# Sync-engine load schedule for the gate tiles in the output-projection phase (`back`)

A Trainium2 kernel in raw Bass, reviewed for correctness before it was run.

## The reference

~~~python
import jax, jax.numpy as jnp
from jax import lax
import numpy as np
D_MODEL = 1024
BATCH = 1
SEQ = 1024
DEPTH = 1
DEC_BATCH = 1
DEC_SEQ = 32
PAST_LEN = 256
CHUNK = 64
N_META = 16
A_HEADS = 8
A_KV_HEADS = 2
A_GROUP = A_HEADS // A_KV_HEADS
A_HEAD_DIM = 64
A_Q = A_HEADS * A_HEAD_DIM
A_KV = A_KV_HEADS * A_HEAD_DIM
IDX_HEADS = 8
IDX_DIM = 64
IDX_Q = IDX_HEADS * IDX_DIM
TOPK_MAX = 256
Q_BLOCK = 128
B_HEADS = 4
B_KEY_DIM = 128
B_VAL_DIM = 128
B_KW = B_HEADS * B_KEY_DIM
B_WIDTH = B_HEADS * B_VAL_DIM
REC_BLOCK = 16
D_FF = 2816
ALPHA = (2.0 * DEPTH) ** 0.25
BETA = (8.0 * DEPTH) ** -0.25
LN_EPS = 1e-5
RMS_EPS = 1e-6
NEG_INF = -1e30
IN_SPLIT = (A_Q, A_KV, A_KV, IDX_Q, IDX_DIM, IDX_HEADS, B_KW, B_KW, B_WIDTH, B_WIDTH, D_MODEL, D_MODEL)
IN_TOTAL = A_Q + 2 * A_KV + IDX_Q + IDX_DIM + IDX_HEADS + 2 * B_KW + 2 * B_WIDTH + 2 * D_MODEL
kernel_name = 'hybrid_dsa_hgrn2_streaming_step'
def layer_norm(x, g, b):
    xf = x.astype(jnp.float32)
    mu = jnp.mean(xf, -1, keepdims=True)
    var = jnp.mean(jnp.square(xf - mu), -1, keepdims=True)
    y = (xf - mu) * lax.rsqrt(var + LN_EPS)
    return (y * g.astype(jnp.float32) + b.astype(jnp.float32)).astype(x.dtype)
def swiglu(x, wg, wu, wd):
    return (jax.nn.silu(x @ wg) * (x @ wu)) @ wd
def ffn_step(h, g, b, wg, wu, wd):
    return layer_norm(ALPHA * h + 0.5 * swiglu(h, wg, wu, wd), g, b)
def alibi_slopes():
    return 2.0 ** (-8.0 * jnp.arange(1, A_HEADS + 1, dtype=jnp.float32) / A_HEADS)
def mixer_inputs(h, w_in, lb):
    B, T, _ = h.shape
    offs = np.cumsum(IN_SPLIT)[:-1].tolist()
    aq, ak, av, iq, ik, iw, bq, bf, bi, bg, ga, gb = jnp.split(h @ w_in, offs, axis=-1)
    att = (aq.reshape(B, T, A_HEADS, A_HEAD_DIM),
           ak.reshape(B, T, A_KV_HEADS, A_HEAD_DIM),
           av.reshape(B, T, A_KV_HEADS, A_HEAD_DIM),
           iq.reshape(B, T, IDX_HEADS, IDX_DIM),
           ik,
           iw * (IDX_HEADS ** -0.5))
    lbh = lb.reshape(B_HEADS, B_KEY_DIM).astype(jnp.float32)
    fx = bf.astype(jnp.float32).reshape(B, T, B_HEADS, B_KEY_DIM)
    logf = jnp.log(lbh + (1.0 - lbh) * jax.nn.sigmoid(fx))
    kk = (1.0 - lbh) * jax.nn.sigmoid(-fx)
    rq = jax.nn.silu(bq.astype(jnp.float32)).reshape(B, T, B_HEADS, B_KEY_DIM)
    rv = bi.astype(jnp.float32).reshape(B, T, B_HEADS, B_VAL_DIM)
    return att, (rq, kk, rv, logf), (bg, ga, gb)
def dsa_block(q, qi, wi, qpos, k, v, ki, kpos, topk, slopes):
    B, Q = q.shape[:2]
    qc = qpos // CHUNK
    kc = kpos // CHUNK
    logits = jnp.einsum('bqhd,bsd->bqhs', qi, ki).astype(jnp.float32) * (IDX_DIM ** -0.5)
    score = jnp.einsum('bqhs,bqh->bqs', jax.nn.relu(logits), wi.astype(jnp.float32))
    score = jnp.where((kc[None, :] <= qc[:, None])[None], score, -jnp.inf)
    _, idx = lax.top_k(score, topk)
    sel_pos = kpos[idx]
    valid = (sel_pos // CHUNK) <= qc[None, :, None]
    take = jax.vmap(lambda a, i: a[i])
    ks = take(k, idx)
    vs = take(v, idx)
    qg = q.reshape(B, Q, A_KV_HEADS, A_GROUP, A_HEAD_DIM)
    s = jnp.einsum('bqhgd,bqkhd->bqhgk', qg, ks).astype(jnp.float32) * (A_HEAD_DIM ** -0.5)
    dist = jnp.abs(qpos[None, :, None] - sel_pos).astype(jnp.float32)
    s = s - slopes.reshape(A_KV_HEADS, A_GROUP)[None, None, :, :, None] * dist[:, :, None, None, :]
    s = jnp.where(valid[:, :, None, None, :], s, NEG_INF)
    p = jax.nn.softmax(s, axis=-1).astype(vs.dtype)
    o = jnp.einsum('bqhgk,bqkhd->bqhgd', p, vs)
    return o.reshape(B, Q, A_Q)
def attend_prompt(q, qi, wi, k, v, ki):
    B, L = q.shape[:2]
    n_frames = L - N_META
    pos = jnp.arange(L, dtype=jnp.int32) - N_META
    topk = min(TOPK_MAX, n_frames // 4)
    slopes = alibi_slopes()
    o_meta = dsa_block(q[:, :N_META], qi[:, :N_META], wi[:, :N_META], pos[:N_META],
                       k, v, ki, pos, topk, slopes)
    nb = n_frames // Q_BLOCK
    def blk(a):
        return a[:, N_META:].reshape((B, nb, Q_BLOCK) + a.shape[2:]).swapaxes(0, 1)
    xs = (blk(q), blk(qi), blk(wi), pos[N_META:].reshape(nb, Q_BLOCK))
    o = lax.map(lambda t: dsa_block(t[0], t[1], t[2], t[3], k, v, ki, pos, topk, slopes), xs)
    o = o.swapaxes(0, 1).reshape(B, n_frames, A_Q)
    return jnp.concatenate([o_meta, o], axis=1)
def attend_sample(q, qi, wi, k, v, ki, cache_k, cache_v, cache_kidx):
    P = cache_k.shape[1]
    T = q.shape[1]
    K_all = jnp.concatenate([cache_k.astype(k.dtype), k], axis=1)
    V_all = jnp.concatenate([cache_v.astype(v.dtype), v], axis=1)
    KI_all = jnp.concatenate([cache_kidx.astype(ki.dtype), ki], axis=1)
    pos = jnp.arange(P + T, dtype=jnp.int32)
    topk = min(TOPK_MAX, (P + T) // 4)
    return dsa_block(q, qi, wi, pos[P:], K_all, V_all, KI_all, pos, topk, alibi_slopes())
def hgrn2_block(S, q, k, v, logf):
    T = q.shape[1]
    b = jnp.cumsum(logf, axis=1)
    causal = jnp.tril(jnp.ones((T, T), dtype=bool))
    diff = b[:, :, None] - b[:, None, :]
    decay = jnp.where(causal[None, :, :, None, None], jnp.exp(jnp.minimum(diff, 0.0)), 0.0)
    A = jnp.einsum('bthk,bshk,btshk->bhts', q, k, decay)
    o = jnp.einsum('bhts,bshv->bthv', A, v) + jnp.einsum('bthk,bhkv->bthv', q * jnp.exp(b), S)
    bT = b[:, -1]
    S_new = S * jnp.exp(bT)[..., None] + jnp.einsum('bshk,bshv->bhkv', k * jnp.exp(bT[:, None] - b), v)
    return S_new, o
def recur_prompt(q, k, v, logf):
    B, L = q.shape[:2]
    nb = L // REC_BLOCK
    def blk(a):
        return a.reshape((B, nb, REC_BLOCK) + a.shape[2:]).swapaxes(0, 1)
    S0 = jnp.zeros((B, B_HEADS, B_KEY_DIM, B_VAL_DIM), jnp.float32)
    def step(S, t):
        return hgrn2_block(S, t[0], t[1], t[2], t[3])
    S, o = lax.scan(step, S0, (blk(q), blk(k), blk(v), blk(logf)))
    return o.swapaxes(0, 1).reshape(B, L, B_HEADS, B_VAL_DIM), S
def mixer_output(h, oa, orec, gates, gn, wa, wb, wo, ln_g, ln_b):
    bg, ga, gb = gates
    B, T = h.shape[:2]
    on = orec * lax.rsqrt(jnp.mean(jnp.square(orec), -1, keepdims=True) + RMS_EPS) * gn.astype(jnp.float32)
    ob = on.reshape(B, T, B_WIDTH).astype(h.dtype) * jax.nn.silu(bg)
    mixed = (jax.nn.sigmoid(ga) * (oa @ wa) + jax.nn.sigmoid(gb) * (ob @ wb)) @ wo
    return layer_norm(ALPHA * h + mixed, ln_g, ln_b)
def setup_inputs(seed: int = 0) -> dict:
    key = jax.random.key(seed)
    ks = iter(jax.random.split(key, 64))
    def nrm(shape, scale=1.0):
        return jax.random.normal(next(ks), shape, jnp.float32) * scale
    din = D_MODEL ** -0.5
    in_scales = (din, din, din * BETA, din, din, din, din, din, din * BETA, din, din, din)
    w_in = jnp.concatenate([nrm((DEPTH, D_MODEL, n), s) for n, s in zip(IN_SPLIT, in_scales)], axis=-1)
    return {
        'x_prompt': nrm((BATCH, SEQ, D_MODEL)),
        'x_sample': nrm((DEC_BATCH, DEC_SEQ, D_MODEL)),
        'cache_k': nrm((DEPTH, DEC_BATCH, PAST_LEN, A_KV_HEADS, A_HEAD_DIM)),
        'cache_v': nrm((DEPTH, DEC_BATCH, PAST_LEN, A_KV_HEADS, A_HEAD_DIM), BETA),
        'cache_kidx': nrm((DEPTH, DEC_BATCH, PAST_LEN, IDX_DIM)),
        'state_hgrn': nrm((DEPTH, DEC_BATCH, B_HEADS, B_KEY_DIM, B_VAL_DIM), 0.5),
        'meta': nrm((N_META, D_MODEL)),
        'ln1_g': 1.0 + nrm((DEPTH, D_MODEL), 0.02),
        'ln1_b': nrm((DEPTH, D_MODEL), 0.02),
        'ffn1_wg': nrm((DEPTH, D_MODEL, D_FF), din),
        'ffn1_wu': nrm((DEPTH, D_MODEL, D_FF), din),
        'ffn1_wd': nrm((DEPTH, D_FF, D_MODEL), (D_FF ** -0.5) * BETA),
        'w_in': w_in,
        'lb_param': nrm((DEPTH + 1, B_KW), 0.1),
        'g_norm': 1.0 + nrm((DEPTH, B_HEADS, B_VAL_DIM), 0.02),
        'w_a_proj': nrm((DEPTH, A_Q, D_MODEL), (A_Q ** -0.5) * BETA),
        'w_b_proj': nrm((DEPTH, B_WIDTH, D_MODEL), (B_WIDTH ** -0.5) * BETA),
        'w_out': nrm((DEPTH, D_MODEL, D_MODEL), din * BETA),
        'ln2_g': 1.0 + nrm((DEPTH, D_MODEL), 0.02),
        'ln2_b': nrm((DEPTH, D_MODEL), 0.02),
        'ffn2_wg': nrm((DEPTH, D_MODEL, D_FF), din),
        'ffn2_wu': nrm((DEPTH, D_MODEL, D_FF), din),
        'ffn2_wd': nrm((DEPTH, D_FF, D_MODEL), (D_FF ** -0.5) * BETA),
        'ln3_g': 1.0 + nrm((DEPTH, D_MODEL), 0.02),
        'ln3_b': nrm((DEPTH, D_MODEL), 0.02),
    }
def reference(x_prompt, x_sample, cache_k, cache_v, cache_kidx, state_hgrn, meta,
              ln1_g, ln1_b, ffn1_wg, ffn1_wu, ffn1_wd, w_in, lb_param, g_norm,
              w_a_proj, w_b_proj, w_out, ln2_g, ln2_b, ffn2_wg, ffn2_wu, ffn2_wd, ln3_g, ln3_b):
    lb_all = jnp.cumsum(jax.nn.softmax(lb_param.astype(jnp.float32), axis=0), axis=0)
    Bp = x_prompt.shape[0]
    hp = jnp.concatenate([jnp.broadcast_to(meta.astype(x_prompt.dtype)[None], (Bp, N_META, meta.shape[-1])), x_prompt], axis=1)
    hs = x_sample
    kp_l, vp_l, kip_l, sp_l, ks_l, vs_l, kis_l, ss_l = [], [], [], [], [], [], [], []
    for l in range(DEPTH):
        hp = ffn_step(hp, ln1_g[l], ln1_b[l], ffn1_wg[l], ffn1_wu[l], ffn1_wd[l])
        (q, k, v, qi, ki, wi), rec, gates = mixer_inputs(hp, w_in[l], lb_all[l])
        oa = attend_prompt(q, qi, wi, k, v, ki)
        orec, Sp = recur_prompt(*rec)
        hp = mixer_output(hp, oa, orec, gates, g_norm[l], w_a_proj[l], w_b_proj[l], w_out[l], ln2_g[l], ln2_b[l])
        hp = ffn_step(hp, ln3_g[l], ln3_b[l], ffn2_wg[l], ffn2_wu[l], ffn2_wd[l])
        kp_l.append(k)
        vp_l.append(v)
        kip_l.append(ki)
        sp_l.append(Sp.astype(state_hgrn.dtype))
        hs = ffn_step(hs, ln1_g[l], ln1_b[l], ffn1_wg[l], ffn1_wu[l], ffn1_wd[l])
        (q, k, v, qi, ki, wi), rec, gates = mixer_inputs(hs, w_in[l], lb_all[l])
        oa = attend_sample(q, qi, wi, k, v, ki, cache_k[l], cache_v[l], cache_kidx[l])
        Ss, orec = hgrn2_block(state_hgrn[l].astype(jnp.float32), *rec)
        hs = mixer_output(hs, oa, orec, gates, g_norm[l], w_a_proj[l], w_b_proj[l], w_out[l], ln2_g[l], ln2_b[l])
        hs = ffn_step(hs, ln3_g[l], ln3_b[l], ffn2_wg[l], ffn2_wu[l], ffn2_wd[l])
        ks_l.append(k)
        vs_l.append(v)
        kis_l.append(ki)
        ss_l.append(Ss.astype(state_hgrn.dtype))
    y_prompt = hp[:, N_META:]
    return (y_prompt, hs, jnp.stack(kp_l), jnp.stack(vp_l), jnp.stack(kip_l), jnp.stack(sp_l),
            jnp.stack(ks_l), jnp.stack(vs_l), jnp.stack(kis_l), jnp.stack(ss_l))
_drawn_inputs = setup_inputs
def setup_inputs(seed=0):
    import zlib
    import numpy as np
    out = dict(_drawn_inputs(seed))
    spreads = {}
    factors = {'cache_k': 5.162,
     'cache_v': 3.524,
     'cache_kidx': 3.097,
     'state_hgrn': 3.796,
     'g_norm': 33.451,
     'ln2_g': 7.743,
     'ln2_b': 16.633,
     'ln3_g': 22.963,
     'ln3_b': 23.809}
    for name, (base, spread) in spreads.items():
        noise = np.random.default_rng([zlib.crc32(name.encode()), seed]).standard_normal(out[name].shape)
        drawn = base * np.exp(spread * noise) if base else spread * noise
        out[name] = __import__('jax').numpy.asarray(drawn.astype(out[name].dtype))
    for name, factor in factors.items():
        out[name] = (out[name] * factor).astype(out[name].dtype)
    return out
~~~

## The kernel before

This version passed the check below.

Parts that the change does not touch are left out, as marked.

~~~python
import math
from contextlib import ExitStack
import concourse.bass as bass
from concourse import mybir
F32 = mybir.dt.float32
F32R = mybir.dt.float32r
BF16 = mybir.dt.bfloat16
I32 = mybir.dt.int32
ALU = mybir.AluOpType
ACT = mybir.ActivationFunctionType
AX = mybir.AxisListType
P = 128
D = 1024
KD = D // P
N_META, SEQ, DEC, PAST = 16, 1024, 32, 256
LP = N_META + SEQ
T = LP + DEC
FF = 2816
NF = FF // P
GROUPS = NF // 2
CW = 384
CHUNKS = [(0, 384), (384, 384), (768, 304)]
TT = [(t * P, min(P, T - t * P)) for t in range((T + P - 1) // P)]
ALPHA = 2.0 ** 0.25
LN_EPS, RMS_EPS = 1e-5, 1e-6
HEADS, DH = 8, 64
QB = 128
NB = SEQ // QB
TOPK = 256
TOPK_S = (PAST + DEC) // 4
NS = PAST + DEC
BH, DK = 4, 128
RB = 80
NRB = LP // RB
FAR = 1e30
LOW = -3.0e38
C_AQ, C_AK, C_AV, C_IQ, C_IK, C_IW, C_BQ, C_BF, C_BI, C_BG, C_GA, C_GB = (
# ... lines 38 to 49 left out
BASE = 16512
class Core:
    IDENT, Y, H_HI, H_LO = 0, 512, 34816, 69120
    UP_RAW, UP_HI, UP_LO, DN_RAW, DN_HI, DN_LO = 103424, 119808, 136192, 152576, 160768, 168960
    HID_HI, HID_LO, GATE, PROD, NORM, SPARE, END = 177152, 185728, 194304, 197376, 200448, 210304, 212832
# ... lines 55 to 57 left out
    def sem(self, name):
        self.sems.append(self.nc.alloc_semaphore(name=name))
# ... lines 60 to 66 left out
    def ps(self, stack, name, shape):
        return stack.enter_context(self.nc.psum_tensor(name, shape, F32))
# ... lines 69 to 88 left out
class Load:
    SLOT = [0, 1, 0, 1, 0, 1, 0, 0, 0]
    BEFORE = {2: 0, 3: 1, 4: 2, 5: 3, 6: 4, 7: 6, 8: 7}
# ... lines 92 to 226 left out
class Ffn:
    BY_TILE = [(3 * j + n, j, n) for j in range(2) for n in range(3)]
    BY_CHUNK = [(2 * n + j, j, n) for n in range(3) for j in range(2)]
    LAST = GROUPS - 1
# ... lines 231 to 388 left out
def front(c, block, dram, st):
# ... lines 390 to 392 left out
    L = f.LAST
# ... lines 394 to 506 left out
class LastNorm:
    PAIR = [2, 2, 2, 0, 1, 2, 0, 1, 2]
    BEFORE = {1: 0, 2: 1, 5: 2, 6: 3, 7: 4, 8: 5}
    NT = len(TT)
    ROWS = 4
    def __init__(self, c, dram, name):
# ... lines 513 to 518 left out
        NT = self.NT
# ... lines 520 to 529 left out
    def stored(self, tile):
        R = self.ROWS
# ... lines 532 to 535 left out
    def stores(self, sp):
        R = self.ROWS
# ... lines 538 to 570 left out
    def normalise(self, act, t):
        n = TT[t][1]
        R = self.ROWS
# ... lines 574 to 611 left out
QCOLS = DEC + SEQ
QUERY_COLS = [(0, LP, DEC), (DEC, N_META, SEQ)]
# ... lines 614 to 635 left out
class Projection:
    FIRST = 4
    def __init__(self, c, name, w, tiles, ps):
# ... lines 639 to 649 left out
        F = self.FIRST
# ... lines 651 to 694 left out
SCORE_AT, SCORE_COLS = score_columns()
SPILLED = [(col, j, func) for col, m, func in ((C_BI, 4, ACT.Copy), (C_BG, 4, ACT.Silu), (C_GA, 8, ACT.Sigmoid),
                                               (C_GB, 8, ACT.Sigmoid)) for j in range(m)]
SP_BI, SP_BG, SP_GA, SP_GB = 0, 4, 8, 16
def index_and_project(c, block, dram, st, f, norm):
# ... lines 700 to 703 left out
    NI = len(tiles)
# ... lines 705 to 708 left out
    NK = len(tiles)
    tiles += [[(col + P * j, P, 0)] for col, j, _ in SPILLED]
    NTL = len(tiles)
# ... lines 712 to 748 left out
    EARLY = 9
# ... lines 750 to 1042 left out
LOOK = 2
PACE = 1.22
# ... lines 1045 to 1072 left out
def mixers(c, dram):
    nc = c.nc
    NT = len(TT)
# ... lines 1076 to 1085 left out
    NRT = NRB + 1
# ... lines 1087 to 1103 left out
    with ExitStack() as st:
# ... lines 1105 to 1154 left out
        NQ = len(quarters)
# ... lines 1156 to 1409 left out
                        act.activation(g[:], g[:], ACT.Exp).then_inc(g_done, 1)
                    elif what in "kv":
                        t0, w = token_span(n)
                        act.wait_ge(turned, 2 * n + (1 if what == "k" else 2))
                        if n >= 2:
                            act.wait_ge(st_mm, n - 1)
                            act.wait_ge(out_mm, n - 1)
                        dst, done = (rk_tok, ktok_done) if what == "k" else (rv_tok, vtok_done)
                        act.activation(dst[0:w, n % 2, :], ps_kv[0:w, :], ACT.Copy).then_inc(done, 1)
                    elif what == "n":
                        for i, (t0, w) in enumerate(CHUNKS):
                            act.wait_ge(r_mm, 3 * n + i + 1)
                            if n >= 1:
                                act.wait_ge(on_done, 3 * n + i - 2)
                            act.activation(rms[:, i, 0:w], ps_n[i][:, 0:w], ACT.Sqrt, bias=eps[:]).then_inc(rms_done, 1)
            @block.vector
            def _(dve):
                dve.wait_ge(lb_in, 32)
                dve.tensor_tensor(lbp[:, 2, :], lbp[:, 0, :], lbp[:, 1, :], ALU.subtract).then_inc(diff_done, 1)
                for m, (src, dst, rows) in enumerate(prep):
                    dve.wait_ge(kv_mm, m + 1)
                    dve.tensor_copy(dst, ps_t[m % 2][0:rows, 0:P]).then_inc(kv_done, 1)
                dve.tensor_copy(ks_t[:, PAST:NS], c.ak[:, LP:T]).then_inc(kv_done, 1)
                def stack_rests(b):
                    q0, m = blocks[b][0:2]
                    for g_ in range(2):
                        q = c.aq[halves[g_], :, q0:q0 + m]
                        dve.wait_ge(qhi_done, 2 * b + g_ + 1)
                        dve.tensor_tensor(q, q, stack[halves[g_], b % 2, 4 * g_:4 * g_ + 4, 0:m].bitcast(F32),
                                          ALU.subtract).then_inc(qlo_done, 1)
                    for g_ in range(2):
                        dve.wait_ge(qlo_done, 2 * b + g_ + 1)
                        dve.tensor_copy(stack[halves[1 - g_], b % 2, 4 * g_:4 * g_ + 4, 0:m],
                                        c.aq[halves[g_], :, q0:q0 + m]).then_inc(crossed, 1)
                def key_rests(x, src, hi, lo):
                    for g_ in range(2):
                        here, there = halves[g_], halves[1 - g_]
                        dve.wait_ge(khi_done, 2 * x + g_ + 1)
                        dve.tensor_tensor(lo[here, g_, :], src[here], hi[here, g_, :].bitcast(F32), ALU.subtract).then_inc(klo_done, 1)
                        dve.tensor_copy(hi[there, g_, :], hi[here, g_, :]).then_inc(k_crossed, 1)
                        dve.wait_ge(klo_done, 2 * x + g_ + 1)
                        dve.tensor_copy(lo[there, g_, :], lo[here, g_, :]).then_inc(k_crossed, 1)
                stack_rests(0)
                key_rests(0, c.ak[:, 0:LP], k_hi, k_lo)
                dve.wait_ge(sig_done, 1)
                dve.tensor_scalar(rest[:], lb[:], -1.0, 1.0, ALU.mult, ALU.add).then_inc(rest_done, 1)
                dve.wait_ge(rest_done, 1)
                dve.wait_ge(cst, 7)
                def sums(h):
                    base = 7 * h
                    dve.wait_ge(sig_done, 2 + h)
                    dve.tensor_scalar(kk[:, h, :], kk[:, h, :], rest[:, h:h + 1], None, ALU.mult).then_inc(d, 1)
                    dve.wait_ge(ln_done, h + 1)
                    dve.tensor_tensor_scan(fx[:, h, :], keep[:], fx[:, h, :], 0.0, ALU.mult, ALU.add).then_inc(d, 1)
                    dve.wait_ge(d, base + 2)
                    rows = per_block(fx[:, h, :])
                    for out, a, b in ((b_mid, RB // 2, LP + DEC // 2), (b_end, RB - 1, T - 1)):
                        dve.tensor_copy(out[:, h, 0:NRB], rows[:, :, a]).then_inc(d, 1)
                        dve.tensor_copy(out[:, h, NRB:NRT], fx[:, h, b:b + 1]).then_inc(d, 1)
                    dve.wait_ge(d, base + 6)
                    dve.tensor_scalar(fx[:, h, LP:T], fx[:, h, LP:T], b_mid[:, h, NRB:NRT], None, ALU.subtract).then_inc(d, 1)
                    dve.wait_ge(d, base + 7)
                    dve.tensor_tensor(rows, rows, b_mid[:, h, 0:NRB].unsqueeze(2).broadcast_to([P, NRB, RB]),
                                      ALU.subtract).then_inc(scanned, 1)
                    if h == BH - 1:
                        base = 7 * BH
                        dve.tensor_tensor(g[:, :, 0:NRT], b_end[:], b_mid[:], ALU.subtract).then_inc(d, 1)
                        dve.tensor_copy(g[:, :, NRT:NRT + 1], b_mid[:, :, NRB:NRT]).then_inc(d, 1)
                        dve.wait_ge(d, base + 2)
                        dve.tensor_tensor(g[:, :, 0:NRB - 1], g[:, :, 0:NRB - 1], b_mid[:, :, 1:NRB], ALU.add).then_inc(d, 1)
                        dve.wait_ge(d, base + 3)
                        dve.memset(state[:, 0], 0.0).then_inc(g_done, 1)
                def peaks(n):
                    b, h = units[n]
                    q0, m, keys, _, far = blocks[b]
                    parts = pieces(keys)
                    if n > LOOK:
                        dve.wait_ge(t_mm, turn_at["T", n - LOOK - 1] + ((keys_tiles(n - LOOK - 1) + 3) // 4))
                    if n >= 2:
                        dve.wait_ge(bias_done, n - 1)
                    for i, (k0, w) in enumerate(parts):
                        x = piece_at[n] + i
                        dve.wait_ge(s_mm, x + 1)
                        dve.tensor_tensor_reduce(prob[0:m, n % (LOOK + 1), k0:k0 + w], ps_s[x % 2][0:m, 0:w], far[:, k0:k0 + w], 1.0,
                                                 -3.0e38, ALU.subtract, ALU.max, peak[0:m, n % 2, i:i + 1]).then_inc(peak_done, 1)
                    dve.wait_ge(peak_done, piece_at[n] + len(parts))
                    if n >= 2:
                        dve.wait_ge(exp_done, n - 1)
                    dve.tensor_scalar(peak_s[0:m, n % 2, 0:len(parts)], peak[0:m, n % 2, 0:len(parts)], -2.0 ** -(h + 1), 3.0e38,
                                      ALU.mult, ALU.min, accum_out=bias[0:m, n % 2:n % 2 + 1]).then_inc(bias_done, 1)
                def keys_tiles(n):
                    return (blocks[units[n][0]][2] + P - 1) // P
                def outputs(b):
                    q0, m = blocks[b][0:2]
                    dve.wait_ge(o_mm, (b + 1) * HEADS)
                    if b >= 1:
                        dve.wait_ge(otok_done, b)
                    dve.reciprocal(inv[0:m, :], total[0:m, b % 2, :]).then_inc(inv_done, 1)
                    dve.wait_ge(inv_done, b + 1)
                    if b >= 1:
                        dve.wait_ge(t_mm, turn_at["X", b - 1] + 1)
                    dve.tensor_tensor(o_tok[0:m, :].rearrange("p (h d) -> p h d", h=HEADS),
                                      ps_o[0:m, :].rearrange("p (h d) -> p h d", h=HEADS),
                                      inv[0:m, :].unsqueeze(2).broadcast_to([m, HEADS, DH]), ALU.mult).then_inc(otok_done, 1)
                for what, n in order:
                    if what == "Q" and n >= 1:
                        stack_rests(n)
                        if n == 2:
                            dve.wait_ge(kv_done, len(prep) + 1)
                            key_rests(1, ks_t[:], ks_hi, ks_lo)
                    elif what == "S":
                        peaks(n)
                    elif what == "V" and n % HEADS == HEADS - 1:
                        outputs(n // HEADS)
                    elif what == "g":
                        sums(n)
                    elif what == "e":
                        h, t0 = quarters[n % NQ]
                        dve.wait_ge(grown, n + 1)
                        dst = (rq if n < NQ else kk)[:, h, t0:t0 + T // 4]
                        dve.tensor_tensor(dst, dst, grow[:, n % 2, :], ALU.mult).then_inc(scaled, 1)
                    elif what == "G":
                        dve.wait_ge(g_done, 2)
                        dve.wait_ge(st_in, 16)
                        dve.tensor_tensor(by_head(sample_state[:]), by_head(sample_state[:]),
                                          g[:, :, NRT:NRT + 1].broadcast_to([P, BH, DK]), ALU.mult).then_inc(st_done, 1)
                    elif what == "a":
                        t0, w = token_span(n)
                        dve.wait_ge(att_mm, n + 1)
                        if n >= 2:
                            dve.wait_ge(out_mm, n - 1)
                        dst = att[0:w, n % 2, 0:BH * w]
                        dve.tensor_scalar(dst, ps_ao[0:w, 0:BH * w], 1e30, -1e30, ALU.min, ALU.max).then_inc(bounded, 1)
                        dve.wait_ge(bounded, n + 1)
                        dve.tensor_tensor(dst.rearrange("p (h t) -> p h t", h=BH), dst.rearrange("p (h t) -> p h t", h=BH),
                                          causal[0:w, :, 0:w], ALU.mult).then_inc(att_done, 1)
                    elif what == "u":
                        dve.wait_ge(st_mm, n + 1)
                        dve.wait_ge(st_done, n + 1)
                        dve.tensor_tensor(grown_state[:], state[:, n % 2] if n < NRB else sample_state[:], ps_u[:],
                                          ALU.add).then_inc(sum_done, 1)
                        dve.wait_ge(sum_done, n + 1)
                        if n >= 1:
                            dve.wait_ge(out_mm, n)
                        dve.tensor_tensor(by_head(state[:, 1 - n % 2]), by_head(grown_state[:]),
                                          g[:, :, n:n + 1].broadcast_to([P, BH, DK]), ALU.mult).then_inc(st_done, 1)
                    elif what == "o":
                        t0, w = token_span(n)
                        dve.wait_ge(out_mm, n + 1)
                        dve.tensor_copy(rq[:, :, t0:t0 + w], by_head(ps_ao[:, 0:BH * w])).then_inc(out_done, 1)
                    elif what == "n":
                        dve.wait_ge(gate_in, 32)
                        for i, (t0, w) in enumerate(CHUNKS):
                            out = rq[:, n, t0:t0 + w]
                            dve.wait_ge(rms_done, 3 * n + i + 1)
                            dve.reciprocal(rms[:, i, 0:w], rms[:, i, 0:w]).then_inc(rinv_done, 1)
                            dve.wait_ge(rinv_done, 3 * n + i + 1)
                            dve.scalar_tensor_tensor(out=out, in0=out, scalar=gn[:, n:n + 1], in1=rms[:, i, 0:w],
                                                     op0=ALU.mult, op1=ALU.mult).then_inc(on_done, 1)
def back(c, block, dram, st):
    wa = dram["w_a_proj"].rearrange("(k p) m -> p k m", p=P)
    wb = dram["w_b_proj"].rearrange("(k p) m -> p k m", p=P)
    wo = dram["w_out"].rearrange("(k p) m -> p k m", p=P)
    at = lambda o, n, s, d=F32: c.at(o, f"mo_{n}", s, d)
    sem = lambda n: c.sem(f"mo_{n}")
    outs = (c.aq, c.rq)
    x_hi, x_lo = at(c.H_HI, "x_hi", [P, 2, 4, T], F32R), at(c.H_LO, "x_lo", [P, 2, 4, T], F32R)
    up_raw, dn_raw = at(c.DN_RAW, "up_raw", [P, KD, P]), at(c.DN_RAW + 4096, "dn_raw", [P, KD, P])
    up_hi, up_lo = at(c.UP_LO, "up_hi", [P, 2, KD, P], F32R), at(c.UP_LO + 8192, "up_lo", [P, 2, KD, P], F32R)
    mix_hi, mix_lo = at(c.DN_HI, "mix_hi", [P, 2, 2, CW], F32R), at(c.DN_HI + 6144, "mix_lo", [P, 2, 2, CW], F32R)
    dn_hi, dn_lo = at(177920, "dn_hi", [P, 2, KD, P], F32R), at(177920 + 8192, "dn_lo", [P, 2, KD, P], F32R)
    sig = [[at(o, f"sig{t}{g}", [P, T]) for g, o in enumerate(os)]
           for t, os in enumerate(((c.UP_HI, c.UP_HI + 4288), (c.UP_HI + 8576, c.DN_HI + 12288)))]
    pa, pb = at(c.GATE, "pa", [P, CW]), at(c.GATE + 1536, "pb", [P, CW])
    with ExitStack() as own:
        ps = [[c.ps(own, f"mo_ps{n}{i}", [P, 512]) for i in range(2)] for n in "ab"]
        ps_dn = [c.ps(own, f"mo_psd{i}", [P, 512]) for i in range(4)]
    up_in, dn_in = sem("up_in"), sem("dn_in")
    sig_in = [sem(f"sig_in{n}") for n in range(3)]
    y_in = sem("y_in")
    x_hi_done, x_lo_done, up_hi_done, up_lo_done, dn_hi_done, dn_lo_done = (
        sem(n) for n in ("xhi", "xlo", "uphi", "uplo", "dnhi", "dnlo"))
    up_mm, mul_done, sum_done, mhi_done, mix_done, dn_mm, y_done = (
        sem(n) for n in ("up_mm", "mul", "sum", "mhi", "mix", "dn_mm", "y"))
    ln = LastNorm(c, dram, "ln3")
    f = ln.f = Ffn(c, st, dram, "ffn2")
    norm = Norm(c, "ln2", f.ps_dn, LN_EPS)
    L = f.LAST
    PAIRS = KD // 2
    BANKS = [4, 4, 4, 2]
    @block.sync
    def _(sp):
        for t in range(KD):
            if t >= 1:
                sp.wait_ge(up_lo_done, t)
            for src, k in ((wa, 0), (wb, 4)):
                sp.dma_start(up_raw[:, k:k + 4, :], src[:, :, t * P:(t + 1) * P]).then_inc(up_in, 16)
            if t >= 1:
                sp.wait_ge(dn_lo_done, t)
            sp.dma_start(dn_raw[:], wo[:, t, :].rearrange("p (n m) -> p n m", m=P)).then_inc(dn_in, 16)
            if t % 2 == 1:
                i = t // 2
                for n, (t0, w) in enumerate(CHUNKS):
                    if i >= 1:
                        sp.wait_ge(mul_done, 12 * (i - 1) + 4 * n + 4)
                    for j in range(2):
                        for g, spilled in enumerate((SP_GA, SP_GB)):
                            sp.dma_start(sig[j][g][:, t0:t0 + w],
                                         c.spill[spilled + 2 * i + j][:, t0:t0 + w]).then_inc(sig_in[n], 16)
            if t == 1:
                sp.dma_start(c.y[:], c.y_spill).then_inc(y_in, 16)
                norm.load(sp, dram)
                for j in range(2):
                    f.load_up_first(sp, j)
        sp.wait_ge(up_lo_done, KD)
        sp.wait_ge(dn_lo_done, KD)
        f.load_down_first(sp)
        f.loads(sp)
        sp.wait_ge(f.up_lo_done, 2 * GROUPS)
        ln.load(sp)
        ln.stores(sp)
    @block.scalar
    def _(act):
        def split_up(t):
            act.wait_ge(up_in, 32 * (t + 1))
            if t >= 2:
                act.wait_ge(up_mm, 6 * (t // 2) - 1 + t % 2)
            act.activation(up_hi[:, t % 2], up_raw[:], ACT.Copy).then_inc(up_hi_done, 1)
        def split_down(t):
            act.wait_ge(dn_in, 16 * (t + 1))
            if t == 0:
                act.wait_ge(x_lo_done, 6)
            if t >= 2:
                act.wait_ge(dn_mm, 24 * (t // 2))
            act.activation(dn_hi[:, t % 2], dn_raw[:], ACT.Copy).then_inc(dn_hi_done, 1)
        for n, (t0, w) in enumerate(CHUNKS):
            for g in range(2):
                act.activation(x_hi[:, g, :, t0:t0 + w], outs[g][:, :, t0:t0 + w], ACT.Copy).then_inc(x_hi_done, 1)
            if n == 0:
                split_up(0)
        split_up(1)
        for t in range(0, KD, 2):
            split_down(t)
            split_down(t + 1)
            if t + 2 < KD:
                split_up(t + 2)
                split_up(t + 3)
        norm.squares(act, 0)
        norm.deviation(act, 0)
        norm.heads(act, 0)
        act.wait_ge(mul_done, 6 * KD)
        f.split_up(act, 0, 0, "none")
        f.split_up(act, 0, 1, "none")
        norm.squares(act, 1)
        norm.deviation(act, 1)
        norm.squares(act, 2)
        f.silu(act, 0, 0, 0, first=True)
        norm.heads(act, 1)
        norm.deviation(act, 2)
        f.silu(act, 0, 1, 0, first=True)
        norm.heads(act, 2)
        f.silu(act, 0, 2, 1, first=True)
        for k in range(3, 6):
            if k == 3:
                f.split_down(act, 0, True)
            if k == 5:
                f.split_up(act, 1, 0, "chunk")
            f.silu(act, 0, k, f.BY_CHUNK[k][2], first=True)
        f.act_middle(act)
        f.split_up(act, L, 1, "tile")
        f.split_down(act, L)
        for k in range(4):
            f.silu(act, L, k, f.BY_CHUNK[k][2], 2)
        ln.deviation(act, 0)
        ln.normalise(act, 0)
        f.silu(act, L, 4, 2, 2)
        ln.deviation(act, 1)
        ln.normalise(act, 1)
        f.silu(act, L, 5, 2, 2)
        ln.deviation(act, 2)
        for s in range(3, ln.NT + 1):
            ln.act_step(act, s)
    @block.gpsimd
    def _(pool):
        def rest_up(t):
            pool.wait_ge(up_hi_done, t + 1)
            pool.tensor_tensor(up_lo[:, t % 2], up_raw[:], up_hi[:, t % 2].bitcast(F32),
                               ALU.subtract).then_inc(up_lo_done, 1)
        def rest_down(t):
            pool.wait_ge(dn_hi_done, t + 1)
            pool.tensor_tensor(dn_lo[:, t % 2], dn_raw[:], dn_hi[:, t % 2].bitcast(F32),
                               ALU.subtract).then_inc(dn_lo_done, 1)
        norm.constants(pool)
        ln.constants(pool)
        rest_up(0)
        rest_up(1)
        for t in range(0, KD, 2):
            rest_down(t)
            rest_down(t + 1)
            if t + 2 < KD:
                rest_up(t + 2)
                rest_up(t + 3)
        pool.wait_ge(up_mm, 3 * KD)
        f.rest_up(pool, 0, 0)
        f.rest_up(pool, 0, 1)
        f.pool_groups(pool)
        for t in range(ln.NT):
            ln.scale(pool, t)
    @block.tensor
    def _(pe):
        def up(i, x):
            n, j = x // 2, x % 2
            t0, w = CHUNKS[n]
            at = 6 * i + x
            if x < 2:
                pe.wait_ge(up_lo_done, 2 * i + j + 1)
            for g in range(2):
                if i == 0 and j == 0:
                    pe.wait_ge(x_lo_done, 2 * n + g + 1)
                if at >= 2:
                    pe.wait_ge(mul_done, 2 * at + g - 3)
                for q in range(4):
                    mm = product3(pe, ps[g][x % 2][:, 0:w], up_hi[:, j, 4 * g + q, :], up_lo[:, j, 4 * g + q, :],
                                  x_hi[:, g, q, t0:t0 + w], x_lo[:, g, q, t0:t0 + w], q == 0, q == 3)
            mm.then_inc(up_mm, 1)
        def down(i, n):
            t0, w = CHUNKS[n]
            if n == 0:
                pe.wait_ge(dn_lo_done, 2 * i + 2)
            pe.wait_ge(mix_done, 6 * i + 2 * n + 2)
            for o in range(KD):
                k = 24 * i + 8 * n + o
                b = BANKS[i]
                if k >= 4:
                    pe.wait_ge(y_done, k - b + 1)
                for j in range(2):
                    mm = product3(pe, ps_dn[o % b][:, 0:w], dn_hi[:, j, o, :], dn_lo[:, j, o, :],
                                  mix_hi[:, n % 2, j, 0:w], mix_lo[:, n % 2, j, 0:w], j == 0, j == 1)
                mm.then_inc(dn_mm, 1)
        for i in range(PAIRS):
            for x in range(3):
                up(i, x)
            down(i, 0)
            up(i, 3)
            if i == PAIRS - 1:
                pe.wait_ge(y_done, 24 * i + 8)
                norm.mean(pe, 0)
                up(i, 4)
                norm.variance(pe, 0)
                down(i, 1)
                up(i, 5)
                pe.wait_ge(y_done, 24 * i + 16)
                norm.mean(pe, 1)
            else:
                up(i, 4)
                down(i, 1)
                up(i, 5)
            down(i, 2)
        norm.variance(pe, 1)
        pe.wait_ge(y_done, 24 * PAIRS)
        norm.mean(pe, 2)
        for x, j, n in f.BY_CHUNK:
            if j == 0:
                norm.ready(pe, n)
            if x < 2:
                pe.wait_ge(f.up_lo_done, j + 1)
            if x >= 3:
                pe.wait_ge(f.prod_done, x - 2)
            f.up(pe, x, j, n)
            if x == 0:
                norm.variance(pe, 2)
        pe.wait_ge(f.dn_lo_done, 1)
        for n in range(3):
            f.down(pe, 0, n, 2 * n + 2, True)
        f.pe_middle(pe)
        f.up_last(pe, 0)
        f.up_last(pe, 1)
        f.up_last(pe, 2)
        f.down_last(pe, 0)
        f.up_last(pe, 3)
        ln.turn(pe, 0)
        f.down_last(pe, 1)
        f.up_last(pe, 4)
        ln.turn(pe, 1)
        f.up_last(pe, 5)
        for t in range(2, 5):
            ln.turn(pe, t)
        f.down_last(pe, 2)
        for t in range(5, ln.NT):
            ln.turn(pe, t)
    @block.vector
    def _(dve):
        def mix(i, x):
            n, j = x // 2, x % 2
            t0, w = CHUNKS[n]
            t, at = 2 * i + j, 6 * i + x
            dve.wait_ge(sig_in[n], 64 * (i + 1))
            if at == 0:
                dve.wait_ge(x_lo_done, 6)
            else:
                dve.wait_ge(mix_done, at)
# ... lines 1811 to 1886 left out
def build(nc, dram):
    c = Core(nc)
    c.spill = nc.dram_tensor("spill", (len(SPILLED), P, T), F32, kind="Internal").ap()
    c.y_spill = nc.dram_tensor("y_spill", (P, KD, T), F32, kind="Internal").ap()
# ... lines 1891 to 1906 left out
_FLAT = {"cache_k": (PAST, P), "cache_v": (PAST, P), "cache_kidx": (PAST, DH)}
_OUTS = [("y_prompt", (SEQ, D), (1, SEQ, D)), ("y_sample", (DEC, D), (1, DEC, D)),
# ... lines 1909 to 1912 left out
def kernel(**inputs):
# ... lines 1914 to 1918 left out
    for name, a in inputs.items():
# ... lines 1920 to 1927 left out
        dram[name] = nc.dram_tensor("in_" + name, a.shape, F32, kind="ExternalInput").ap()
    for name, shape, _ in _OUTS:
        dram[name] = nc.dram_tensor("out_" + name, shape, F32, kind="ExternalOutput").ap()
# ... lines 1931 to 1934 left out
~~~

## The change

The output mixing walks eight weight tiles in pairs, and each pair needs four spilled sigmoid-gate rows in SBUF. The change issues the gate loads for pair `i` with the first weight tile of the pair, instead of after the second. The gates then arrive sooner and the first `mix` has less to wait for. The reuse waits on `mul_done` and the per-chunk counts on `sig_in` stay as they were.

~~~diff
--- before.py
+++ after.py
@@ -1606,9 +1606,9 @@
                 sp.dma_start(up_raw[:, k:k + 4, :], src[:, :, t * P:(t + 1) * P]).then_inc(up_in, 16)
             if t >= 1:
                 sp.wait_ge(dn_lo_done, t)
             sp.dma_start(dn_raw[:], wo[:, t, :].rearrange("p (n m) -> p n m", m=P)).then_inc(dn_in, 16)
-            if t % 2 == 1:
+            if t % 2 == 0:
                 i = t // 2
                 for n, (t0, w) in enumerate(CHUNKS):
                     if i >= 1:
                         sp.wait_ge(mul_done, 12 * (i - 1) + 4 * n + 4)
~~~

## The check

The check is the build for the chip, then a run in the instruction-level simulator with its race detector on. The run must end, and the outputs must be finite and agree with the reference within bounds. The ways it can end:

A. it passes
B. a data race: two accesses to the same memory (SBUF, PSUM or DRAM) that nothing orders, a PSUM bank conflict among them
C. a semaphore race: a wait that different increments can meet, or an increment or clear that is not ordered with a wait and can change what the wait sees
D. deadlock or hang: instructions wait on each other for ever, whether the build finds the cycle, the simulator stops, or the run times out
E. NaN or inf turns up in an output or on the way
F. wrong values: finite, but they differ from the reference by more than the check allows
G. a read of memory that was never written or still holds another tile's data, or an access out of bounds
H. the build refuses the kernel: no space, an operand or instruction that the hardware rules do not allow, or a check of the builder such as low-precision accumulation
I. the chip stops the program with an error

## The review, before the run

**Deadlock: checked.** At `t = 2i` SP now waits for `mul_done` up to `12*(i-1)+4*2+4 = 12i` before it loads raw tile `2i+1`.
- Reaching 12i needs only pair `i-1`: weight tiles `2i-2` and `2i-1`, its gates (issued at `t = 2i-2`) and, for the downs, `y`, loaded at `t == 1`.
- ACT runs `split_down(2i-2)` and `split_down(2i-1)` before `split_up(2i)`. Pool keeps the same order.
- PE needs `dn_lo_done >= 2i` for pair `i-1`, and SP has passed `wait_ge(dn_lo_done, t)` with the same value.
- No cycle appears. Raw tile `2i+1` merely arrives later.

**Semaphore counts: safe.** `if t % 2 == 0` still fires four times with `i = 0..3`. Each chunk gets 2×2 DMAs of 16, so 64 per pair, matching `dve.wait_ge(sig_in[n], 64 * (i + 1))`. Pair `i+1`'s loads of a chunk wait for the multiplies of pair `i` in that chunk, so two rounds never share a count in flight.

**Reuse of `sig` between pairs: safe.** The `mul_done` wait still covers it. FFN2's write into `UP_HI` waits for `mul_done` 6*KD = 48.

**DRAM `spill`: safe as far as shown.** It is written in the projection phase, with the mixers in between.

**First trip, `i = 0`: this is what changed.** There is no `mul_done` wait here.
- Before, these loads sat at `t = 1`, behind `sp.wait_ge(dn_lo_done, 1)`.
- That implies `rest_down(0)`, which implies `split_down(0)`, which runs `act.wait_ge(x_lo_done, 6)`.
- So the old loads began only after every read of `c.aq` and `c.rq` by the `x_hi` and `x_lo` splits.
- Now they are issued at `t = 0` with no wait at all, alongside ACT's `x_hi` copies and the `x_lo` subtractions.

**Does `sig` overlap those operands?** One row is 1072×4 = 4288 bytes.
- Three rows lie at 119808..132672. The fourth, at `c.DN_HI + 12288`, covers 173056..177344, which also passes `HID_HI` = 177152.
- `c.aq` and `c.rq` are taken as [P, 4, T], 17152 bytes each. Their addresses are in lines left out, but the original waits narrow them down.
- They cannot lie in 34816..103424 (`x_hi`, `x_lo`), nor in 136192..160768 (`up_hi`, `up_lo`, `up_raw`, `dn_raw`), because those are written without waiting for `x_lo_done` 6.
- `split_down(0)` waits for `x_lo_done` 6 before writing `dn_hi` at 177920, so one operand very likely covers part of 177920..194304.
- `mix` at `at == 0` has the same wait. That fits an operand under `pa`/`pb` (194304..197376) or under `mix_hi`/`mix_lo` (160768..173056).
- Packing from `DN_HI` gives 160768..177920 and 177920..195072, which explains both waits. The first array would then contain the whole fourth gate row.
- An array at `HID_HI` would overlap that row by 192 bytes.
- An array anywhere in 103424..136192 must meet the rows at 119808, because only 16384 bytes lie before them.
- The change is clean only if one operand sits in the Y region and the other starts at or above 177344.

With an overlap, the DMA overwrites `c.aq` or `c.rq` while ACT and the `x_lo` subtraction read it. No semaphore orders the two, so the race detector should report it before values are compared. If it slipped through, corrupted mixer inputs would give wrong values.

**Other points.** `c.y`, `norm.load` and `f.load_up_first` stay at `t == 1`, behind `dn_lo_done`. Shapes, dtypes, PSUM use and numerics are unchanged. No read of unwritten memory is added, since `mix` still waits for `sig_in`.

**Least trust:** the `i == 0` gate loads at `t == 0`, which lost the indirect order behind `x_lo_done`.

Chances: A 22%, B 70%, C 1%, D 3%, E 1%, F 2%, G 1%, H 0%, I 0%.

Forecast: B.

## The result

The version failed with a data race.

~~~text
RaceCondition: Single-core race (core 0)
WRITE(mo_sig11_12356) without proper synchronization with prior op READ(aq_2418) which is DVE instruction #1740, but this WRITE is only synchronized with DVE instructions through #1739. The current op is SDMA packets on HWDGE queue of SP (qSPDynamicHW) engines 0,1,2,3,4,5,6,7,8,9,10,11,12,13,14,15 (#125 on engine 0).
Prior Instruction I-15895 : DVE TensorTensor wait:S[mo_xhi]>=1 out=[dt.float32r@mo_x_lo_12344_set:[[8576, 128], [1072, 4], [1, 384]]] in=[dt.float32@aq_2418_set:[[4288, 128], [1072, 4], [1, 384]], dt.float32@mo_x_hi_12343_set:[[8576, 128], [1072, 4], [1, 384]]] op=AluOpType.subtract  update:S[mo_xlo]++1
Current Instruction I-12394 :  SP DMACopy out=[dt.float32@mo_sig11_12356_set:[[1072, 128], [1, 384]]] in=[dt.float32@spill_set+2332672:[[1072, 128], [1, 384]]] queue=qSPDynamicHW mode=Copy oob_is_err=True cce_op=AluOpType.bypass single_packet=False ant_dge_precooked=True  update:S[mo_sig_in0]+=16
~~~

## The repair

A later version passed the same check. Against the failing version:

~~~diff
--- before.py
+++ after.py
@@ -1593,35 +1593,39 @@
         sem(n) for n in ("up_mm", "mul", "sum", "mhi", "mix", "dn_mm", "y"))
     ln = LastNorm(c, dram, "ln3")
     f = ln.f = Ffn(c, st, dram, "ffn2")
     norm = Norm(c, "ln2", f.ps_dn, LN_EPS)
     L = f.LAST
     PAIRS = KD // 2
     BANKS = [4, 4, 4, 2]
     @block.sync
     def _(sp):
+        def load_sig(t, n, j, g):
+            t0, w = CHUNKS[n]
+            sp.dma_start(sig[j][g][:, t0:t0 + w], c.spill[(SP_GA, SP_GB)[g] + t + j][:, t0:t0 + w]).then_inc(sig_in[n], 16)
         for t in range(KD):
             if t >= 1:
                 sp.wait_ge(up_lo_done, t)
             for src, k in ((wa, 0), (wb, 4)):
                 sp.dma_start(up_raw[:, k:k + 4, :], src[:, :, t * P:(t + 1) * P]).then_inc(up_in, 16)
             if t >= 1:
                 sp.wait_ge(dn_lo_done, t)
             sp.dma_start(dn_raw[:], wo[:, t, :].rearrange("p (n m) -> p n m", m=P)).then_inc(dn_in, 16)
             if t % 2 == 0:
-                i = t // 2
-                for n, (t0, w) in enumerate(CHUNKS):
-                    if i >= 1:
-                        sp.wait_ge(mul_done, 12 * (i - 1) + 4 * n + 4)
-                    for j in range(2):
-                        for g, spilled in enumerate((SP_GA, SP_GB)):
-                            sp.dma_start(sig[j][g][:, t0:t0 + w],
-                                         c.spill[spilled + 2 * i + j][:, t0:t0 + w]).then_inc(sig_in[n], 16)
+                for n in range(3):
+                    if t >= 2:
+                        sp.wait_ge(mul_done, 6 * (t - 2) + 4 * n + 4)
+                    for j, g in ((0, 0), (0, 1), (1, 0), (1, 1))[:4 if t else 3]:
+                        load_sig(t, n, j, g)
+            if t == 1:
+                sp.wait_ge(x_lo_done, 5)
+                for n in range(3):
+                    load_sig(0, n, 1, 1)
             if t == 1:
                 sp.dma_start(c.y[:], c.y_spill).then_inc(y_in, 16)
                 norm.load(sp, dram)
                 for j in range(2):
                     f.load_up_first(sp, j)
         sp.wait_ge(up_lo_done, KD)
         sp.wait_ge(dn_lo_done, KD)
         f.load_down_first(sp)
         f.loads(sp)
~~~

## Which parts matter

Each of these was run through the same check:

- only the part of the repair at lines 1602 to 1602 (from `for t in range(KD):`) of the failing version: failed with a data race, as before

## Why

The cause is the change of `if t % 2 == 1:` to `if t % 2 == 0:` in the sync program of `back`. It moves the first round of gate loads from `t = 1` to `t = 0`. At `i = 0` the `mul_done` wait is skipped, and at `t = 0` SP passes none of the `up_lo_done` and `dn_lo_done` waits either. Nothing in `back` then holds these DMAs.

The message names the DMA exactly. Its semaphore is `mo_sig_in0`, so `n = 0`. One spill row is 128 × 1072 = 137216 elements, and 2332672 / 137216 = 17 = `SP_GB` + 0 + 1, so `i = 0`, `j = 1`, `g = 1`. It is the fourth gate DMA at `t = 0`, writing chunk 0 of `sig[1][1]` at `c.DN_HI + 12288` (173056).

The read it collides with is the DVE subtraction that waits for `S[mo_xhi]>=1`, reads `aq` and writes `x_lo`. The first `x_hi_done` increment comes from ACT's copy with `n = 0`, `g = 0`, where `outs[0]` is `c.aq`. So `sig[1][1]` shares bytes with `c.aq`. SP is ordered with DVE only through #1739, and this read is #1740.

The earlier placement was ordered by an indirect chain:
- At `t = 1` SP first passes `sp.wait_ge(dn_lo_done, t)`.
- That needs `rest_down(0)`, which needs `split_down(0)`.
- `split_down(0)` runs behind `act.wait_ge(x_lo_done, 6)`, the sixth and last `x_lo` increment.

No wait in the gate loop states this dependence. It came only from where the loop stood.

The repair keeps three of the four `i = 0` gate rows at `t = 0` through the slice `[:4 if t else 3]`, and issues `load_sig(0, n, 1, 1)` for all chunks at `t == 1`. On the reading above, these two edits together remove the fault; the run that passed had the whole repair. PE's `pe.wait_ge(x_lo_done, 2 * n + g + 1)` gives the order of the increments: the fifth is `n = 2`, `g = 0`, the last subtraction that reads `c.aq`. So `sp.wait_ge(x_lo_done, 5)` covers every one of these DVE subtractions that reads `c.aq`. The counts still close: three DMAs at `t = 0` and one at `t = 1` give 64 on each `sig_in[n]`.

This is a cure. The overwriting DMA is issued only after the reads have finished.

At its place the added wait is already implied, because SP has just passed `dn_lo_done >= 1`, which implies `x_lo_done >= 6`. The version before the change passed on that chain alone. The late load without the extra wait should therefore also pass (not run). The explicit wait states the dependence directly.

The helper `load_sig` has nothing to do with the fault. That part of the repair run alone failed as before. For `t >= 2` the rewritten loop is the same as the failing one: 6 * (t − 2) equals 12 * (i − 1), and the spill index `+ t + j` equals `+ 2 * i + j`.

Three things stay open:
- The address of `c.aq` is not printed. The range 160768 to 177920 fits the message but is not proved.
- ACT's `x_hi` copies also read `c.aq` with no order against the early DMA. The tool reported only the DVE read.
- The message shows a missing order. It does not show that any value was damaged in this run.

The three rows that the repair leaves at `t = 0` raised no race in the passing run.

## On a chip

Yes, it could do harm: the gate load could land in `c.aq` before ACT or DVE has read it, and parts of `x_hi` or `x_lo` would then be built from gate values, giving wrong outputs without an error. This rests on the overlap that the tool reported and on the Trainium skill's "DMA: Bandwidth & Descriptors", which says that the DMA engines do not wait on semaphores themselves, so a semaphore wait that is to hold them back must stand on the issuing sequencer. No chip run is shown.

## The review in hindsight

The forecast was right, and so was the cause. The deciding step was asking which order the `i = 0` loads had enjoyed at `t = 1`. The review followed `dn_lo_done` back through `rest_down(0)` and `split_down(0)` to `act.wait_ge(x_lo_done, 6)`, and saw that `t = 0` lacks it. It then inferred an overlap with the fourth gate row from the waits that other buffers carry, although the addresses of `c.aq` and `c.rq` were in lines left out. The row it singled out, at `c.DN_HI + 12288`, is the one in the message.

One step is too narrow: "The change is clean only if one operand sits in the Y region and the other starts at or above 177344." Both operands together take 34304 bytes, so by size alone both could also lie above 177344, ending at 211648, below `END` at 212832, or both in the Y region, 512 to 34816, which is exactly 34304 bytes. The conclusion did not depend on this.

## What to carry to other kernels

When a load is moved earlier, list every wait its queue had passed at the old place, follow each one back to what it implies, and ask which of those facts the bytes of the destination, or of the source, needed. A first trip that skips its reuse wait is one place to look: "nothing of this loop to wait for" says nothing about an earlier tenant of the same addresses. Check each destination separately, because here three of the four rows could go early and only the one that shares bytes with a live operand had to stay behind its readers.
